# A change to a kernel

A Trainium2 kernel in raw Bass. Each change is traced through the code before it is run; then its result is given, and at the end why.

## The inputs

From the reference program:

~~~python
D_MODEL = 1024
BATCH = 1
SEQ = 1024
DEPTH = 2
HEAD_DIM = 64
A_HEADS = D_MODEL // 4 // HEAD_DIM
A_WIDTH = A_HEADS * HEAD_DIM
B_HEADS = D_MODEL // 2 // (2 * HEAD_DIM)
B_QK = B_HEADS * 2 * HEAD_DIM
B_V = B_HEADS * 2 * HEAD_DIM
C_WIDTH = D_MODEL // 4
MIX_WIDTH = A_WIDTH + B_V + C_WIDTH
IN_COLS = 3 * A_WIDTH + 2 * B_QK + B_V + 3 * C_WIDTH
SPLITS = (A_WIDTH, 2 * A_WIDTH, 3 * A_WIDTH,
          3 * A_WIDTH + B_QK, 3 * A_WIDTH + 2 * B_QK, 3 * A_WIDTH + 2 * B_QK + B_V,
          3 * A_WIDTH + 2 * B_QK + B_V + C_WIDTH, 3 * A_WIDTH + 2 * B_QK + B_V + 2 * C_WIDTH)
DILATED_PATTERNS = ((128, 1), (512, 4), (2048, 16))
Q_BLOCK = 128
CONV_WIDTH = 3
D_FF = ((8 * D_MODEL // 3 + 127) // 128) * 128
ROPE_THETA = 500000.0
ROPE_FRACTION = 4
NORM_EPS = 1e-6
SUBLN_EPS = 1e-5
kernel_name = "hybrid_dilated_diffattn_shortconv_block"
_drawn_inputs = setup_inputs
def setup_inputs(seed: int = 0) -> dict:
    key = jax.random.key(seed)
    ks = jax.random.split(key, 16)
    def nrm(k, shape, scale):
        return jax.random.normal(k, shape, jnp.float32) * scale
    return {
        "x": nrm(ks[0], (BATCH, SEQ, D_MODEL), 1.0),
        "positions": jnp.tile(jnp.arange(SEQ, dtype=jnp.int32)[None, :], (BATCH, 1)),
        "norm_mix_g": 1.0 + nrm(ks[1], (DEPTH, D_MODEL), 0.05),
        "w_in": nrm(ks[2], (DEPTH, D_MODEL, IN_COLS), D_MODEL ** -0.5),
        "lambda_q1": nrm(ks[3], (DEPTH, HEAD_DIM), 0.1),
        "lambda_k1": nrm(ks[4], (DEPTH, HEAD_DIM), 0.1),
        "lambda_q2": nrm(ks[5], (DEPTH, HEAD_DIM), 0.1),
        "lambda_k2": nrm(ks[6], (DEPTH, HEAD_DIM), 0.1),
        "subln_g": 1.0 + nrm(ks[7], (DEPTH, 2 * HEAD_DIM), 0.05),
        "conv_mix_w": nrm(ks[8], (DEPTH, CONV_WIDTH, C_WIDTH), CONV_WIDTH ** -0.5),
        "w_out": nrm(ks[9], (DEPTH, MIX_WIDTH, D_MODEL), MIX_WIDTH ** -0.5),
        "norm_ffn_g": 1.0 + nrm(ks[10], (DEPTH, D_MODEL), 0.05),
        "w_up": nrm(ks[11], (DEPTH, D_MODEL, 2 * D_FF), D_MODEL ** -0.5),
        "conv_ffn_w": nrm(ks[12], (DEPTH, CONV_WIDTH, D_FF), CONV_WIDTH ** -0.5),
        "w_down": nrm(ks[13], (DEPTH, D_FF, D_MODEL), D_FF ** -0.5),
        "final_g": 1.0 + nrm(ks[14], (D_MODEL,), 0.05),
    }
def setup_inputs(seed=0):
    import zlib
    import numpy as np
    out = dict(_drawn_inputs(seed))
    spreads = {}
    factors = {}
    for name, (base, spread) in spreads.items():
        noise = np.random.default_rng([zlib.crc32(name.encode()), seed]).standard_normal(out[name].shape)
        drawn = base * np.exp(spread * noise) if base else spread * noise
        out[name] = __import__('jax').numpy.asarray(drawn.astype(out[name].dtype))
    for name, factor in factors.items():
        out[name] = (out[name] * factor).astype(out[name].dtype)
    return out
~~~

## The kernel

This version passes the check below. Parts that the changes do not touch are left out, as marked.

~~~python
import math
from contextlib import ExitStack
import numpy as np
import concourse.bass as bass
import concourse.mybir as mybir
P = 128
D_MODEL = 1024
SEQ = 1024
DEPTH = 2
HEAD_DIM = 64
A_UNITS = D_MODEL // 4 // P
B_UNITS = D_MODEL // 2 // P
C_UNITS = D_MODEL // 4 // P
D_FF = ((8 * D_MODEL // 3 + 127) // 128) * 128
F_TILES = D_FF // P
KT = D_MODEL // P
QB = SEQ // P
HALF = 512
TAPS = 3
# ... lines 20 to 24 left out
NORM_EPS, SUBLN_EPS = 1e-6, 1e-5
# ... lines 26 to 28 left out
ATTENDING = A_UNITS + B_UNITS
LAYER_TILES = 4 * MIX_UNITS + 3 * F_TILES
# ... lines 31 to 36 stand in the diff
V_SUBLN_SCALED = V_NEG_LAM + 1
LAY = V_SUBLN_SCALED + 1
V_FFN_G, V_NEXT_G = LAY, LAY + KT
V_SUBLN = V_NEXT_G + KT
# ... lines 41 to 63 left out
EARLY, OPENED = (0, 1, 2), (3, 4)
LATE = (5, 6, 7)
NARROW = "narrow"
OUT_TILES = EARLY + OPENED + (NARROW,) + LATE
OUT_ORDER = OPENED + EARLY + LATE
# ... lines 69 to 81 left out
def weight_plan():
    plan, halves, downs = [], 0, 0
    for layer in range(DEPTH):
# ... lines 85 to 90 left out
        for f in range(F_TILES):
            for up in range(2):
                halves += 2
                plan.append((layer, "tile", hidden_tile(f, up), "halves", halves + (2 if f + up == 0 else 0)))
# ... lines 95 to 101 stand in the diff
    def __init__(self):
        self.count = {}
# ... lines 104 to 106 left out
def build(nc, x_t, positions, stream, vectors, first_g, rope, identity, causal, dilation, out_t):
# ... lines 108 to 112 left out
    with ctx:
        def sbuf(name, shape, dtype=f32):
            return ctx.enter_context(nc.sbuf_tensor(name, shape, dtype))
        def sem(name):
            return ctx.enter_context(nc.semaphore(name))
        h = sbuf("h", [P, KT, SEQ])
        x_hi = sbuf("x_hi", [P, KT, SEQ], f32r)
        x_lo = sbuf("x_lo", [P, KT, SEQ], f32r)
# ... lines 121 to 123 left out
        q_split = sbuf("q_split", [P, 2, SEQ], f32r)
        k_twice = sbuf("k_twice", [P, 2, SEQ], f32r)
        k_lo = sbuf("k_lo", [P, 2, SEQ], f32r)
        v_cur = sbuf("v_cur", [P, QB, P])
        q_next, k_next = sbuf("q_next", [P, SEQ]), sbuf("k_next", [P, SEQ])
# ... lines 129 to 131 left out
        rstd_all = sbuf("rstd_all", [P, SEQ])
        padded = sbuf("padded", [P, TAPS - 1 + SEQ])
        cos_t, sin_t = sbuf("cos_t", [P, SEQ]), sbuf("sin_t", [P, SEQ])
        eye, ones = sbuf("eye", [P, P]), sbuf("ones", [P, P])
# ... lines 136 to 138 left out
        gain = sbuf("gain", [P, KT])
        neg_top = sbuf("neg_top", [P, 2, 2])
        total_share = sbuf("total_share", [P, 2, 2, 2])
        total, share = total_share[:, 0, :, :], total_share[:, 1, :, :]
        head_sums = sbuf("head_sums", [P, QB])
        factor = sbuf("factor", [P, 2])
        rs = sbuf("rs", [P, 3, QB])
        ps = ctx.enter_context(nc.psum_tensor("ps", [P, 8, HALF], f32))
        mix_hi, mix_lo = q_split[:, 0, :], q_split[:, 1, :]
        shuffled, gated_x, gated_b = h[:, 5, :], h[:, 4, :], h[:, 5, :]
        turn_by = heads[:, 5, 0:2]
        lam, lam_exp = heads[:, 6, 0:2 * DEPTH], heads[:, 7, 0:2 * DEPTH]
        place, angle, turns = (v_cur[:, n, :] for n in range(3))
        sine, cosine = heads[:, 0, :], heads[:, 1, :]
        squares = (q_next[:, :], k_next[:, :], v_next[:, :], v_cur[:, :, :].rearrange("p b d -> p (b d)"),
                   padded[:, TAPS - 1:], prob[:, 0, 1, :], prob[:, 1, 0, :], prob[:, 1, 1, :])
        diagonal = prob[:, 0, 0, :]
        turned_groups = (padded[:, TAPS - 1:TAPS - 1 + HALF], padded[:, TAPS - 1 + HALF:])
        low, high = slice(0, HEAD_DIM), slice(HEAD_DIM, P)
        halves_of_t = (slice(0, HALF), slice(HALF, SEQ))
        def bank(b, n=1):
            return ps[:, b:b + n, :].rearrange("p b t -> p (b t)")
        PROJ, SCORE, TURNED, HEAD = 0, 2, 6, 7
# ... lines 162 to 170 stand in the diff
        stage_free = sem("stage_free")
        w_ready = sem("w_ready")
        pool_seq = sem("pool_seq")
# ... lines 174 to 180 stand in the diff
        angle_ready, tables_free = sem("angle_ready"), sem("tables_free")
        dve_seq, act_seq = sem("dve_seq"), sem("act_seq")
# ... lines 183 to 189 stand in the diff
        v_turned, v_kept = sem("v_turned"), sem("v_kept")
        score_done, top_done = sem("score_done"), sem("top_done")
        exp_done, share_ready, prob_ready = sem("exp_done"), sem("share_ready"), sem("prob_ready")
        turned_done, turned_out = sem("turned_done"), sem("turned_out")
        head_done, head_out = sem("head_done"), sem("head_out")
        heads_ready, heads_turned, mix_kept = sem("heads_ready"), sem("heads_turned"), sem("mix_kept")
        conv_done = sem("conv_done")
        mix_by_pool, mix_hi_done, mix_lo_done = sem("mix_by_pool"), sem("mix_hi_done"), sem("mix_lo_done")
        final_hi, final_lo = sem("final_hi"), sem("final_lo")
# ... lines 199 to 204 stand in the diff
            return (layer * ATTENDING + u) * QB + i
        def group_count(layer, u, i):
            per_unit = [sum(len(groups(n, v < A_UNITS)) for n in range(QB)) for v in range(ATTENDING)]
# ... lines 208 to 211 left out
        def _(sp):
            sp.dma_start(vec[:, :, :].rearrange("p l v -> p (l v)"), vectors).then_inc(vectors_in, 16)
            def load(n):
                layer, kind, which, _, _ = plan[n]
# ... lines 216 to 224 left out
                else:
# ... lines 226 to 228 left out
                    sp.dma_start(rows[:, 0:some, :],
                                 stream[first:first + 4 * some - 3:4, :, columns].rearrange("u p n -> p u n"))\
                      .then_inc(stage_full[s], 16)
                    sp.dma_start(rows[:, some, :], stream[base + out_rows_tile(some), :, columns])\
# ... lines 233 to 239 stand in the diff
                    if m in SPLIT_BY_POOL:
                        sp.wait_ge(mix_by_pool, layer * len(SPLIT_BY_POOL) + m + 1)
                    elif m != FINAL:
                        sp.wait_ge(mix_lo_done, layer * 4 + n - len(SPLIT_BY_POOL) + 1)
                    else:
                        sp.wait_ge(conv_done, (layer + 1) * C_UNITS)
# ... lines 246 to 248 left out
            for layer in range(DEPTH):
# ... lines 250 to 254 left out
                for _ in range(PROJECTED // 2):
                    load(n)
                    n += 1
                load_h(layer)
# ... lines 259 to 268 stand in the diff
            used = {"halves": half_done, "downs": down_done}
            tile = [0]
            def split():
                n = tile[0]
                tile[0] += 1
                s, kind = n % W_SLOTS, plan[n][1]
                wide = slice(0, P * len(EARLY) if kind == NARROW else D_MODEL)
                pool.wait_ge(stage_full[s], seen(stage_full[s], 32 if kind == "out" else 16))
                if n >= W_SLOTS:
                    _, _, _, by, count = plan[n - W_SLOTS]
                    pool.wait_ge(used[by], count)
                pool.tensor_copy(w_hi[:, s, wide], stage[:, s, wide]).then_inc(pool_seq, 1)
                pool.wait_ge(pool_seq, seen(pool_seq))
                pool.tensor_tensor(w_lo[:, s, wide], stage[:, s, wide], w_hi[:, s, wide].bitcast(f32), ALU.subtract)\
                    .then_inc(pool_seq, 1)
# ... lines 284 to 306 stand in the diff
                pool.wait_ge(pool_seq, seen(pool_seq))
# ... lines 308 to 314 stand in the diff
                for m in SPLIT_BY_POOL:
                    split_mix(layer, m)
                for _ in range(len(OUT_TILES) - 1):
                    split()
# ... lines 319 to 326 stand in the diff
            tile, half, down_tiles, turned = [0], [0], [0], [0]
            held, pair_held = {}, {}
            def next_tile():
                n = tile[0]
                tile[0] += 1
                return n
            def ready(n):
                pe.wait_ge(w_ready, n + 1)
                return n % W_SLOTS
            def take_bank(b):
                if b in held:
                    pe.wait_ge(evac_done, held[b] + 1)
            def half_ends(b, instruction):
                instruction.then_inc(half_done, 1)
                held[b] = half[0]
                half[0] += 1
            def three_pass(out, s, w, hi, lo, start, stop):
# ... lines 344 to 371 stand in the diff
                        ended = three_pass(bank(DOWN + 2 * pair + t), s, slice(m * P, (m + 1) * P),
                                           mix_hi[:, halves_of_t[t]], mix_lo[:, halves_of_t[t]], True, True)
# ... lines 374 to 418 stand in the diff
                    if g:
                        pe.wait_ge(top_done, 2 * (g - 1) + 2 - j)
                    for n in range(0, keys, HALF):
                        wide = min(HALF, keys - n)
                        out = ps[:, SCORE + 2 * j + n // HALF, 0:wide]
                        pe.matmul(out, q_split[:, j, queries], k_twice[:, j, n:n + wide], start=True, stop=False)
                        ended = pe.matmul(out, q_split[:, j, queries], k_lo[:, j, n:n + wide], start=False, stop=True)
                    ended.then_inc(score_done, 1)
            def turn_group(g, i, dilated, layer, u, n):
                j, b0, blocks = groups(i, dilated)[n]
# ... lines 429 to 434 left out
                for b in range(blocks):
                    ended = pe.transpose(ps[:, TURNED, b * P:(b + 1) * P], prob[:, g % 2, j, (b0 + b) * P:(b0 + b + 1) * P],
# ... lines 437 to 439 left out
            def attend_group(g, i, dilated, layer, u, n):
# ... lines 441 to 446 left out
                for b in range(b0, b0 + blocks):
                    ended = pe.matmul(ps[:, HEAD, at:at + wide], turned_groups[count % 2][:, (b - b0) * P:(b - b0 + 1) * P],
                                      v_cur[:, b, dims], start=b == 0, stop=b == i)
                return ended
            def turn_v():
                for b in range(QB):
                    ended = pe.transpose(ps[:, IDLE[b // 4], (b % 4) * P:(b % 4 + 1) * P],
                                         v_next[:, b * P:(b + 1) * P], eye[:, :])
                ended.then_inc(v_turned, 1)
            def turn_heads(layer, u):
                if u < A_UNITS:
                    pe.wait_ge(head_out, 2 * (step_of(layer, u, QB - 1) + 1))
                else:
                    pe.wait_ge(heads_ready, layer * B_UNITS + u - A_UNITS + 1)
                for b in range(QB):
                    ended = pe.transpose(ps[:, IDLE[b // 4], (b % 4) * P:(b % 4 + 1) * P], heads[:, b, :], eye[:, :])
# ... lines 463 to 473 stand in the diff
                    for i in range(QB):
# ... lines 475 to 511 left out
            def out_projection(layer):
# ... lines 513 to 527 left out
                banks = [b for m in OPENED for b in OPEN_BANKS[m]]
# ... lines 529 to 535 left out
                for m in LATE:
                    n = next_tile()
                    ready(n)
                    for t in range(2):
                        take_bank(PROJ + t)
# ... lines 541 to 602 stand in the diff
                act.activation(turned_groups[turned[0] % 2][:, 0:size], ps[:, TURNED, 0:size], ACT.Copy)\
# ... lines 604 to 610 left out
            def keep_mix(layer, u):
                act.wait_ge(heads_turned, seen(heads_turned))
                by = 1.0 if u < A_UNITS else gain_of(layer, V_SUBLN_SCALED, 0)
# ... lines 614 to 687 left out
            def conv_center(out, tap):
                act.wait_ge(gate_ready, seen(gate_ready))
                act.activation(out, padded[:, TAPS - 1:], ACT.Copy, scale=tap).then_inc(gate_used, 1)
            def hidden(layer, f):
                conv_center(k_next[:, :], gain_of(layer, V_CONV_FFN + TAPS * f, 2))
                act.wait_ge(conv_ready, seen(conv_ready))
                act.activation(k_next[:, :], k_next[:, :], ACT.Silu).then_inc(silu_done, 1)
                act.wait_ge(value_ready, seen(value_ready))
                act.activation(mix_hi, k_next[:, :], ACT.Copy).then_inc(hi_ready, 1)
# ... lines 697 to 704 stand in the diff
            act.wait_ge(angle_ready, seen(angle_ready))
# ... lines 706 to 709 left out
            act.activation(lam_exp[:, :], ps[:, TURNED, 0:2 * DEPTH], ACT.Exp).then_inc(lam_exped, 1)
# ... lines 711 to 713 left out
            for head in (0, HEAD_DIM):
# ... lines 715 to 728 stand in the diff
            half, adds = [0], [0]
            def evacuate(t, out, b):
                dve.wait_ge(half_done, half[0] + 1)
                dve.tensor_tensor(out[:, halves_of_t[t]], bank(b), rstd_all[:, halves_of_t[t]], ALU.mult)\
                   .then_inc(evac_done, 1)
                half[0] += 1
            def add_out(layer, m, t, b):
                dve.wait_ge(h_back[m], 16 * (layer + 1))
                dve.wait_ge(half_done, half[0] + 1)
# ... lines 738 to 755 stand in the diff
                   .then_inc(dve_seq, 1)
                dve.wait_ge(dve_seq, seen(dve_seq))
                dve.tensor_scalar(y.bitcast(i32), y.bitcast(i32), -1.0, float(0x5F3759DF), ALU.mult, ALU.add)\
                   .then_inc(dve_seq, 1)
                dve.wait_ge(dve_seq, seen(dve_seq))
                for _ in range(3):
                    dve.scalar_tensor_tensor(t, y, -0.5, y, ALU.mult, ALU.mult).then_inc(dve_seq, 1)
                    dve.wait_ge(dve_seq, seen(dve_seq))
                    dve.tensor_tensor(t, t, mean, ALU.mult).then_inc(dve_seq, 1)
                    dve.wait_ge(dve_seq, seen(dve_seq))
# ... lines 766 to 782 stand in the diff
                dve.wait_ge(evac_done, half[0])
                dve.stream_shuffle(shuffled, x[:, :], swap).then_inc(dve_seq, 1)
                dve.wait_ge(dve_seq, seen(dve_seq))
                dve.tensor_tensor(shuffled, shuffled, sin_t[:, :], ALU.mult).then_inc(dve_seq, 1)
                dve.tensor_tensor(x[:, :], x[:, :], cos_t[:, :], ALU.mult).then_inc(dve_seq, 1)
                dve.wait_ge(dve_seq, seen(dve_seq, 2))
                dve.tensor_tensor(x[:, :], x[:, :], shuffled, ALU.add).then_inc(next_ready, 1)
# ... lines 790 to 860 left out
            def evacuate_projection(layer, u, i):
# ... lines 862 to 873 left out
                        dve.wait_ge(h_saved[4], 16 * layer)
# ... lines 875 to 882 stand in the diff
                else:
                    dve.wait_ge(tables_in, 16 * 4)
                rotate(q_next)
                evacuate(0, v_next[:, :], PROJ)
# ... lines 887 to 934 left out
            def out_projection(layer):
# ... lines 936 to 941 left out
                banks = [b for m in OPENED for b in OPEN_BANKS[m]]
                for n, m in enumerate(OPENED):
                    for t in range(2):
                        add_out(layer, m, t, banks[2 * n + t])
                for n, m in enumerate(EARLY):
                    for t in range(2):
                        add_out(layer, m, t, banks[(2 * n + t) % 4])
# ... lines 949 to 957 stand in the diff
                for back in (1, 2):
                    tap = gain_of(layer, V_CONV_FFN + TAPS * f, TAPS - 1 - back)
                    dve.scalar_tensor_tensor(k_next[:, :], padded[:, TAPS - 1 - back:TAPS - 1 - back + SEQ], tap,
# ... lines 961 to 978 stand in the diff
            dve.wait_ge(dve_seq, seen(dve_seq))
# ... lines 980 to 1018 left out
            for layer in range(DEPTH):
# ... lines 1020 to 1023 left out
                dve.tensor_tensor(vec[:, layer, c], vec[:, layer, c],
                                  vec[:, layer, V_LAM_INIT:V_LAM_INIT + 1], ALU.subtract).then_inc(dve_seq, 1)
                dve.wait_ge(dve_seq, seen(dve_seq))
                dve.tensor_tensor(vec[:, layer, V_SUBLN_SCALED:V_SUBLN_SCALED + 1],
                                  vec[:, layer, V_SUBLN:V_SUBLN + 1],
                                  vec[:, layer, V_ONE_LESS:V_ONE_LESS + 1], ALU.mult).then_inc(dve_seq, 1)
                dve.wait_ge(dve_seq, seen(dve_seq))
            dve.memset(k_lo[:, :, :].bitcast(f32), 0.0).then_inc(dve_seq, 1)
# ... lines 1032 to 1054 stand in the diff
    def projection(w, c):
        return w[:, c:c + P].reshape(KT, P, P).transpose(1, 0, 2).reshape(P, KT * P)
# ... lines 1057 to 1062 left out
    tiles = []
    for layer in range(DEPTH):
# ... lines 1065 to 1091 left out
    for layer in range(DEPTH):
# ... lines 1093 to 1121 left out
    out = nc.dram_tensor("out_t", (D_MODEL, SEQ), mybir.dt.float32, kind="ExternalOutput").ap()
# ... lines 1123 to 1125 left out
~~~

## The check

Each version is built for the chip and then run in the instruction-level simulator with its race detector on. The run must end, and the outputs must be finite and agree with the reference within bounds. A version can fail by a data race, a semaphore race, a deadlock, NaN or inf, wrong values, a read of memory that it has not written, or a refusal by the build. The simulator fills memory that was never written with NaN and refuses most reads of bytes that still belong to an earlier tile.

## Change 1, to the kernel above

~~~diff
--- before.py
+++ after.py
@@ -31,6 +31,8 @@
 TILES = DEPTH * LAYER_TILES
 W_SLOTS = 2
 DOWN_PAIRS = 3
+ADDS = (F_TILES + 1) * KT
+OUT_BY_DVE, OUT_BY_POOL = (0, 1, 2, 3, 4), (5, 6, 7)
 V_CONV_MIX = 0
 V_CONV_FFN = V_CONV_MIX + TAPS * C_UNITS
 V_NEG_LAM = V_CONV_FFN + TAPS * F_TILES
@@ -95,7 +97,7 @@
             if f:
                 downs += KT
                 plan.append((layer, "tile", down_tile(f - 1), "downs", downs))
-        downs += KT
+        downs += 2 * KT
         plan.append((layer, "tile", down_tile(F_TILES - 1), "downs", downs))
     return plan
 class Seen:
@@ -162,9 +164,13 @@
         DOWN = SCORE
         SPARE = SCORE + 2
         IDLE = (SCORE + 1, SCORE + 3)
+        LAST_DOWN = (SCORE, SCORE + 1, TURNED, HEAD)
+        SUMS = (HEAD, TURNED)
         OPEN_BANKS = {OPENED[0]: (PROJ, PROJ + 1), OPENED[1]: (SCORE, SCORE + 2)}
         def groups(i, dilated):
             return [(j, b, min(4, i + 1 - b)) for j in ((1, 0) if dilated else (0,)) for b in range(0, i + 1, 4)]
+        def half_added(layer, m, t):
+            return (layer + 1) * ADDS - (2 - t) * KT + m + 1
         def gain_of(layer, column, m):
             return vec[:, layer, column + m:column + m + 1]
         stage_full = [sem(f"stage_full{s}") for s in range(W_SLOTS)]
@@ -174,7 +180,7 @@
         vectors_in, gain_in = sem("vectors_in"), sem("gain_in")
         eye_in, masks_in = sem("eye_in"), sem("masks_in")
         pos_in, tables_in = sem("pos_in"), sem("tables_in")
-        x_in = [sem(f"x_in{m}") for m in range(KT)]
+        x_in = [[sem(f"x_in{t}_{m}") for m in range(KT)] for t in range(2)]
         h_saved = [sem(f"h_saved{m}") for m in range(KT)]
         h_back = [sem(f"h_back{m}") for m in range(KT)]
         lam_ready, lam_summed, lam_exped = sem("lam_ready"), sem("lam_summed"), sem("lam_exped")
@@ -183,7 +189,7 @@
         x_hi_ready, x_lo_ready = sem("x_hi_ready"), sem("x_lo_ready")
         half_done, evac_done = sem("half_done"), sem("evac_done")
         down_done, add_done = sem("down_done"), sem("add_done")
-        squares_ready, pairs_ready = sem("squares_ready"), sem("pairs_ready")
+        squares_ready, pairs_ready = [sem(f"squares_ready{t}") for t in range(2)], sem("pairs_ready")
         partial_ready, sum_done = sem("partial_ready"), sem("sum_done")
         diag_ready, spread_done, rstd_ready = sem("diag_ready"), sem("spread_done"), sem("rstd_ready")
         next_ready, hi_kept, cur_ready = sem("next_ready"), sem("hi_kept"), sem("cur_ready")
@@ -199,6 +205,7 @@
         value_ready, hi_ready, mix_ready = sem("value_ready"), sem("hi_ready"), sem("mix_ready")
         gate_ready, gate_used = sem("gate_ready"), sem("gate_used")
         conv_ready, silu_done = sem("conv_ready"), sem("silu_done")
+        out_scaled, out_by_pool = sem("out_scaled"), sem("out_by_pool")
         out_ready, out_done = sem("out_ready"), sem("out_done")
         block = ctx.enter_context(nc.Block())
         def step_of(layer, u, i):
@@ -233,7 +240,7 @@
                       .then_inc(stage_full[s], 16)
             def save_h(layer):
                 for m in range(KT):
-                    sp.wait_ge(add_done, (layer * F_TILES - 1) * KT + m + 1)
+                    sp.wait_ge(add_done, half_added(layer - 1, m, 1))
                     sp.dma_start(saved_h[m * P:(m + 1) * P, :], h[:, m, :]).then_inc(h_saved[m], 16)
             def load_h(layer):
                 for n, m in enumerate(MIX_ORDER + (FINAL,)):
@@ -259,10 +266,15 @@
                 for _ in range(len(OUT_TILES) - 2 + 3 * F_TILES):
                     load(n)
                     n += 1
-            for m in range(KT):
-                sp.wait_ge(out_ready, m + 1)
-                sp.dma_start(out_t[m * P:(m + 1) * P, :], h[:, m, :]).then_inc(out_done, 16)
-            sp.wait_ge(out_done, 16 * KT)
+            for t in range(2):
+                for m in range(KT):
+                    if m in OUT_BY_POOL:
+                        sp.wait_ge(out_by_pool, len(OUT_BY_POOL) * t + OUT_BY_POOL.index(m) + 1)
+                    else:
+                        sp.wait_ge(out_ready, len(OUT_BY_DVE) * t + OUT_BY_DVE.index(m) + 1)
+                    sp.dma_start(out_t[m * P:(m + 1) * P, halves_of_t[t]], h[:, m, halves_of_t[t]])\
+                      .then_inc(out_done, 16)
+            sp.wait_ge(out_done, 2 * 16 * KT)
         @block.gpsimd
         def _(pool):
             seen = Seen()
@@ -284,23 +296,27 @@
                 pool.wait_ge(pool_seq, seen(pool_seq))
                 pool.sem_inc(w_ready, 1)
                 pool.sem_inc(stage_free, 1)
-            def add_squares(m, other):
-                pool.tensor_tensor(squares[m], squares[m], squares[other], ALU.add).then_inc(pool_seq, 1)
+            def add_squares(t, m, other):
+                part = halves_of_t[t]
+                pool.tensor_tensor(squares[m][:, part], squares[m][:, part], squares[other][:, part], ALU.add)\
+                    .then_inc(pool_seq, 1)
                 pool.wait_ge(pool_seq, seen(pool_seq))
-            def start_sums():
+            def start_sums(t):
                 for m in (0, 2, 4):
-                    pool.wait_ge(squares_ready, seen(squares_ready, 2))
-                    add_squares(m, m + 1)
-            def end_sums():
-                pool.wait_ge(squares_ready, seen(squares_ready, 2))
-                add_squares(6, 7)
-                add_squares(0, 2)
+                    pool.wait_ge(squares_ready[t], seen(squares_ready[t], 2))
+                    add_squares(t, m, m + 1)
+            def end_sums(t):
+                pool.wait_ge(squares_ready[t], seen(squares_ready[t], 2))
+                add_squares(t, 6, 7)
+                add_squares(t, 0, 2)
                 pool.sem_inc(pairs_ready, 1)
             def sums_and_splits():
                 split()
-                start_sums()
+                start_sums(0)
                 split()
-                end_sums()
+                end_sums(0)
+                start_sums(1)
+                end_sums(1)
             def split_mix(layer, m):
                 pool.wait_ge(mix_kept, 2 * (layer * FINAL + m + 1))
                 pool.tensor_copy(x_hi[:, m, :], h[:, m, :]).then_inc(pool_seq, 1)
@@ -308,7 +324,14 @@
                 pool.tensor_tensor(x_lo[:, m, :], h[:, m, :], x_hi[:, m, :].bitcast(f32), ALU.subtract)\
                     .then_inc(mix_by_pool, 1)
             for layer in range(DEPTH):
-                sums_and_splits()
+                if layer:
+                    sums_and_splits()
+                else:
+                    split()
+                    split()
+                    for t in range(2):
+                        start_sums(t)
+                        end_sums(t)
                 for _ in range(len(PROJECTIONS) - 2 + 1):
                     split()
                 pool.wait_ge(half_done, layer * LAYER_HALVES + PROJECTED)
@@ -319,8 +342,15 @@
                 sums_and_splits()
                 for _ in range(3 * F_TILES - 2):
                     split()
-            start_sums()
-            end_sums()
+            for t in range(2):
+                start_sums(t)
+                end_sums(t)
+            pool.wait_ge(out_scaled, len(OUT_BY_POOL))
+            for t in range(2):
+                pool.wait_ge(rstd_ready, 4 * DEPTH + t + 1)
+                for m in OUT_BY_POOL:
+                    part = h[:, m, halves_of_t[t]]
+                    pool.tensor_tensor(part, part, rstd_all[:, halves_of_t[t]], ALU.mult).then_inc(out_by_pool, 1)
         @block.tensor
         def _(pe):
             seen = Seen()
@@ -344,28 +374,30 @@
                 pe.matmul(out, w_hi[:, s, w], hi, start=start, stop=False)
                 pe.matmul(out, w_hi[:, s, w], lo, start=False, stop=False)
                 return pe.matmul(out, w_lo[:, s, w], hi, start=False, stop=stop)
-            def project_half(n, t, b):
+            def project_half(n, t, b, spreading=False):
                 s = ready(n)
                 take_bank(b)
                 for k in range(KT):
+                    if spreading and k == KT // 2:
+                        spread(1)
                     ended = three_pass(bank(b), s, slice(k * P, (k + 1) * P), x_hi[:, k, halves_of_t[t]],
                                        x_lo[:, k, halves_of_t[t]], k == 0, k == KT - 1)
                 half_ends(b, ended)
-            def project():
+            def project(spreading=False):
                 n = next_tile()
-                for t in range(2):
-                    project_half(n, t, PROJ + t)
+                project_half(n, 0, PROJ, spreading)
+                project_half(n, 1, PROJ + 1)
             def out_rows(n, t, b, units, start, stop):
                 s = n % W_SLOTS
                 for u in units:
                     ended = three_pass(bank(b), s, slice(u * P, (u + 1) * P), x_hi[:, u, halves_of_t[t]],
                                        x_lo[:, u, halves_of_t[t]], start and u == units[0], stop and u == units[-1])
                 return ended
-            def down(pairs=DOWN_PAIRS):
+            def down():
                 s = ready(next_tile())
                 pe.wait_ge(mix_ready, seen(mix_ready))
                 for m in range(KT):
-                    pair = m % pairs
+                    pair = m % DOWN_PAIRS
                     if pair in pair_held:
                         pe.wait_ge(add_done, pair_held[pair] + 1)
                     for t in range(2):
@@ -374,45 +406,51 @@
                     ended.then_inc(down_done, 1)
                     pair_held[pair] = down_tiles[0]
                     down_tiles[0] += 1
-            def sum_squares():
+            def last_down(layer):
+                s = ready(next_tile())
+                pe.wait_ge(mix_ready, seen(mix_ready))
+                for n in range(2 * KT):
+                    t, m = n // KT, n % KT
+                    pe.wait_ge(add_done, half_added(layer, 0, 0) - 1 + max(0, n - len(LAST_DOWN) + 1))
+                    three_pass(bank(LAST_DOWN[n % len(LAST_DOWN)]), s, slice(m * P, (m + 1) * P),
+                               mix_hi[:, halves_of_t[t]], mix_lo[:, halves_of_t[t]], True, True).then_inc(down_done, 1)
+            def sum_squares(t):
                 pe.wait_ge(partial_ready, seen(partial_ready))
-                for b in range(QB):
-                    ended = pe.matmul(ps[:, HEAD, b:b + 1], squares[0][:, b * P:(b + 1) * P], ones[:, 0:1],
+                for b in range(QB // 2):
+                    block_of_t = slice(t * HALF + b * P, t * HALF + (b + 1) * P)
+                    ended = pe.matmul(ps[:, SUMS[t], b:b + 1], squares[0][:, block_of_t], ones[:, 0:1],
                                       start=True, stop=True)
                 ended.then_inc(sum_done, 1)
-            def spread():
+            def spread(t):
                 pe.wait_ge(diag_ready, seen(diag_ready))
-                for t in range(2):
-                    ended = pe.matmul(bank(SCORE + t), ones[:, :], diagonal[:, halves_of_t[t]], start=True, stop=True)
-                ended.then_inc(spread_done, 1)
+                pe.matmul(bank(SCORE + t), ones[:, :], diagonal[:, halves_of_t[t]], start=True, stop=True)\
+                  .then_inc(spread_done, 1)
             def start_normed(order):
                 tiles = (next_tile(), next_tile())
-                banks = (PROJ, SPARE)
                 for t in range(2):
                     take_bank(PROJ + t)
-                for n, first_bank in zip(tiles, banks):
-                    s = ready(n)
-                    for k in order:
-                        w = slice(k * P, (k + 1) * P)
-                        if n == tiles[0]:
-                            pe.wait_ge(x_hi_ready, seen(x_hi_ready))
-                        for t in range(2):
+                    for n, first_bank in zip(tiles, (PROJ, SPARE)):
+                        s = ready(n)
+                        for k in order:
+                            w = slice(k * P, (k + 1) * P)
+                            if n == tiles[0]:
+                                pe.wait_ge(x_hi_ready, seen(x_hi_ready))
                             pe.matmul(bank(first_bank + t), w_hi[:, s, w], x_hi[:, k, halves_of_t[t]],
                                       start=k == order[0], stop=False)
                             pe.matmul(bank(first_bank + t), w_lo[:, s, w], x_hi[:, k, halves_of_t[t]],
                                       start=False, stop=False)
-                sum_squares()
-                for n, first_bank in zip(tiles, banks):
-                    for k in order:
-                        w = slice(k * P, (k + 1) * P)
-                        if n == tiles[0]:
-                            pe.wait_ge(x_lo_ready, seen(x_lo_ready))
-                        for t in range(2):
+                        if t and n == tiles[0]:
+                            spread(0)
+                    for n, first_bank in zip(tiles, (PROJ, SPARE)):
+                        for k in order:
+                            w = slice(k * P, (k + 1) * P)
+                            if n == tiles[0]:
+                                pe.wait_ge(x_lo_ready, seen(x_lo_ready))
                             ended = pe.matmul(bank(first_bank + t), w_hi[:, n % W_SLOTS, w],
                                               x_lo[:, k, halves_of_t[t]], start=False, stop=k == order[-1])
-                            if k == order[-1]:
-                                half_ends(first_bank + t, ended)
-                spread()
+                        half_ends(first_bank + t, ended)
+                        if n == tiles[0]:
+                            sum_squares(t)
             def scores(g, i):
                 keys, queries = (i + 1) * P, slice(i * P, (i + 1) * P)
                 for j in (1, 0):
@@ -463,11 +501,12 @@
                 ended.then_inc(heads_turned, 1)
             def attention(layer):
                 first_half = layer * LAYER_HALVES
-                project()
+                project(spreading=True)
                 project()
                 for u in range(ATTENDING):
                     dilated = u < A_UNITS
                     if u == 0:
+                        pe.wait_ge(eye_in, 16)
                         pe.wait_ge(cur_ready, layer * ATTENDING + 1)
                         pe.wait_ge(hi_kept, 4 * (layer * ATTENDING + 1))
                         scores(step_of(layer, 0, 0), 0)
@@ -541,62 +580,62 @@
                         half_ends(PROJ + t, out_rows(n, t, PROJ + t, tuple(range(MIX_UNITS)), True, True))
             pe.wait_ge(lam_ready, seen(lam_ready))
             pe.matmul(ps[:, TURNED, 0:2 * DEPTH], ones[:, :], lam[:, :], start=True, stop=True).then_inc(lam_summed, 1)
-            pe.wait_ge(eye_in, 16)
             for layer in range(DEPTH):
                 start_normed(tuple(range(KT)))
                 attention(layer)
                 out_projection(layer)
                 start_normed(OUT_ORDER)
-                project()
+                project(spreading=True)
                 project()
                 down()
                 for _ in range(F_TILES - 2):
                     project()
                     project()
                     down()
-                down(pairs=2)
-            sum_squares()
-            spread()
+                last_down(layer)
+            for t in range(2):
+                sum_squares(t)
+                spread(t)
         @block.scalar
         def _(act):
             seen = Seen()
             turned = [0]
-            def head_tile(m, by):
-                act.activation(x_hi[:, m, :], h[:, m, :], ACT.Copy, scale=by).then_inc(x_hi_ready, 1)
-            def square_tile(p, m):
-                act.activation(squares[p], h[:, m, :], ACT.Square).then_inc(squares_ready, 1)
-            def keep_rstd():
+            def head_tile(m, t, by):
+                act.activation(x_hi[:, m, halves_of_t[t]], h[:, m, halves_of_t[t]], ACT.Copy, scale=by)\
+                   .then_inc(x_hi_ready, 1)
+            def square_tile(p, m, t):
+                act.activation(squares[p][:, halves_of_t[t]], h[:, m, halves_of_t[t]], ACT.Square)\
+                   .then_inc(squares_ready[t], 1)
+            def keep_rstd(t):
                 act.wait_ge(spread_done, seen(spread_done))
-                act.activation(rstd_all[:, :], bank(SCORE, 2), ACT.Copy).then_inc(rstd_ready, 1)
+                act.activation(rstd_all[:, halves_of_t[t]], bank(SCORE + t), ACT.Copy).then_inc(rstd_ready, 1)
             def prepare_loaded():
-                for m in range(KT):
-                    act.wait_ge(x_in[m], 16)
-                    square_tile(m, m)
-                    if KT // 2 <= m < KT - 1:
-                        head_tile(m - KT // 2, gain[:, m - KT // 2:m - KT // 2 + 1])
-                for m in range(KT // 2 - 1, KT):
-                    head_tile(m, gain[:, m:m + 1])
+                for t in range(2):
+                    for m in range(KT):
+                        act.wait_ge(x_in[t][m], 16)
+                        head_tile(m, t, gain[:, m:m + 1])
+                        square_tile(m, m, t)
             def prepare_ffn(layer):
                 done = layer * LAYER_HALVES + PROJECTED + OUT_EARLY
+                last = OUT_ORDER[-1]
                 for p, m in enumerate(OUT_ORDER[:-1]):
-                    act.wait_ge(evac_done, done + 2 * p + 2)
-                    square_tile(p, m)
-                act.wait_ge(half_done, done + 2 * KT)
-                for m in OUT_ORDER[:3]:
-                    head_tile(m, gain_of(layer, V_FFN_G, m))
-                act.wait_ge(evac_done, done + 2 * KT)
-                square_tile(KT - 1, OUT_ORDER[-1])
-                for m in OUT_ORDER[3:]:
-                    head_tile(m, gain_of(layer, V_FFN_G, m))
+                    for t in range(2):
+                        act.wait_ge(evac_done, done + 2 * p + t + 1)
+                        square_tile(p, m, t)
+                for t in range(2):
+                    act.wait_ge(half_done, done + 2 * KT - 1 + t)
+                    for m in OUT_ORDER[:-1]:
+                        head_tile(m, t, gain_of(layer, V_FFN_G, m))
+                    act.wait_ge(evac_done, done + 2 * KT - 1 + t)
+                    head_tile(last, t, gain_of(layer, V_FFN_G, last))
+                    square_tile(KT - 1, last, t)
             def prepare_next(layer):
-                done = ((layer + 1) * F_TILES - 1) * KT
-                for m in range(KT):
-                    act.wait_ge(add_done, done + m + 1)
-                    square_tile(m, m)
-                    if KT // 2 <= m < KT - 1:
-                        head_tile(m - KT // 2, gain_of(layer, V_NEXT_G, m - KT // 2))
-                for m in range(KT // 2 - 1, KT):
-                    head_tile(m, gain_of(layer, V_NEXT_G, m))
+                for t in range(2):
+                    for m in range(KT):
+                        act.wait_ge(add_done, half_added(layer, m, t))
+                        square_tile(m, m, t)
+                        if layer < DEPTH - 1:
+                            head_tile(m, t, gain_of(layer, V_NEXT_G, m))
             def keep_turned(g, i, dilated, n):
                 size = groups(i, dilated)[n][2] * P
                 act.wait_ge(turned_done, turned[0] + 1)
@@ -697,8 +736,10 @@
             act.dma_start(place.bitcast(i32), positions).then_inc(pos_in, 16)
             act.dma_start(turn_by[:, :], rope).then_inc(pos_in, 16)
             act.dma_start(gain[:, :], first_g).then_inc(gain_in, 16)
-            for m in range(KT):
-                act.dma_start(h[:, m, :], x_t[m * P:(m + 1) * P, :]).then_inc(x_in[m], 16)
+            for t in range(2):
+                for m in range(KT):
+                    act.dma_start(h[:, m, halves_of_t[t]], x_t[m * P:(m + 1) * P, halves_of_t[t]])\
+                       .then_inc(x_in[t][m], 16)
             act.dma_start(eye[:, :], identity).then_inc(eye_in, 16)
             act.dma_start(causal_mask[:, :], causal).then_inc(masks_in, 16)
             act.dma_start(dilated_mask[:, :], dilation).then_inc(masks_in, 16)
@@ -715,14 +756,20 @@
                 for table, source in ((sin_t, sine), (cos_t, cosine)):
                     act.dma_start(table[head:head + ROPE_DIMS, :], source).then_inc(tables_in, 16)
             for layer in range(DEPTH):
-                keep_rstd()
+                keep_rstd(0)
+                keep_rstd(1)
                 attention(layer)
                 prepare_ffn(layer)
-                keep_rstd()
+                keep_rstd(0)
+                keep_rstd(1)
                 for f in range(F_TILES):
                     hidden(layer, f)
                 prepare_next(layer)
-            keep_rstd()
+            for m in OUT_BY_POOL:
+                act.activation(h[:, m, :], h[:, m, :], ACT.Copy, scale=gain_of(DEPTH - 1, V_NEXT_G, m))\
+                   .then_inc(out_scaled, 1)
+            keep_rstd(0)
+            keep_rstd(1)
         @block.vector
         def _(dve):
             seen = Seen()
@@ -738,18 +785,27 @@
                 dve.tensor_tensor(h[:, m, halves_of_t[t]], bank(b), h[:, m, halves_of_t[t]], ALU.add)\
                    .then_inc(evac_done, 1)
                 half[0] += 1
-            def absorb(order, g_of):
+            def absorb(t, order, g_of):
                 for m in order:
                     dve.wait_ge(x_hi_ready, seen(x_hi_ready))
-                    dve.scalar_tensor_tensor(x_lo[:, m, :], h[:, m, :], g_of(m), x_hi[:, m, :].bitcast(f32),
+                    dve.scalar_tensor_tensor(x_lo[:, m, halves_of_t[t]], h[:, m, halves_of_t[t]], g_of(m),
+                                             x_hi[:, m, halves_of_t[t]].bitcast(f32),
                                              ALU.mult, ALU.subtract).then_inc(x_lo_ready, 1)
-            def add_down(m, pairs=DOWN_PAIRS):
+            def add_down(m):
                 dve.wait_ge(down_done, adds[0] + 1)
-                dve.tensor_tensor(h[:, m, :], bank(DOWN + 2 * (m % pairs), 2), h[:, m, :], ALU.add)\
+                dve.tensor_tensor(h[:, m, :], bank(DOWN + 2 * (m % DOWN_PAIRS), 2), h[:, m, :], ALU.add)\
                    .then_inc(add_done, 1)
                 adds[0] += 1
-            def rsqrt(sums, width, eps):
-                mean, y, t = rs[:, 0, :], rs[:, 1, :], rs[:, 2, :]
+            def add_last_down():
+                dve.wait_ge(add_done, adds[0])
+                for n in range(2 * KT):
+                    t, m = n // KT, n % KT
+                    dve.wait_ge(down_done, adds[0] + 1)
+                    dve.tensor_tensor(h[:, m, halves_of_t[t]], bank(LAST_DOWN[n % len(LAST_DOWN)]),
+                                      h[:, m, halves_of_t[t]], ALU.add).then_inc(add_done, 1)
+                    adds[0] += 1
+            def rsqrt(sums, width, eps, many=QB):
+                mean, y, t = rs[:, 0, 0:many], rs[:, 1, 0:many], rs[:, 2, 0:many]
                 dve.tensor_scalar(mean, sums, 1.0 / width, eps, ALU.mult, ALU.add).then_inc(dve_seq, 1)
                 dve.wait_ge(dve_seq, seen(dve_seq))
                 dve.tensor_scalar(y.bitcast(i32), mean.bitcast(i32), 1, None, ALU.arith_shift_right)\
@@ -766,17 +822,31 @@
                     dve.scalar_tensor_tensor(y, t, 1.5, y, ALU.add, ALU.mult).then_inc(dve_seq, 1)
                     dve.wait_ge(dve_seq, seen(dve_seq))
                 return y
-            def start_norm():
+            def partial(t):
+                part = halves_of_t[t]
                 dve.wait_ge(pairs_ready, seen(pairs_ready))
-                dve.tensor_tensor(squares[4], squares[4], squares[6], ALU.add).then_inc(dve_seq, 1)
+                dve.tensor_tensor(squares[4][:, part], squares[4][:, part], squares[6][:, part], ALU.add)\
+                   .then_inc(dve_seq, 1)
                 dve.wait_ge(dve_seq, seen(dve_seq))
-                dve.tensor_tensor(squares[0], squares[0], squares[4], ALU.add).then_inc(partial_ready, 1)
+                dve.tensor_tensor(squares[0][:, part], squares[0][:, part], squares[4][:, part], ALU.add)\
+                   .then_inc(partial_ready, 1)
+            def roots(t):
                 dve.wait_ge(sum_done, seen(sum_done))
-                y = rsqrt(ps[:, HEAD, 0:QB], D_MODEL, NORM_EPS)
-                blocks = [P, QB, P]
-                dve.tensor_tensor(diagonal.rearrange("p (b q) -> p b q", q=P),
+                y = rsqrt(ps[:, SUMS[t], 0:QB // 2], D_MODEL, NORM_EPS, QB // 2)
+                blocks = [P, QB // 2, P]
+                dve.tensor_tensor(diagonal[:, halves_of_t[t]].rearrange("p (b q) -> p b q", q=P),
                                   eye[:, :].unsqueeze(1).broadcast_to(blocks), y.unsqueeze(2).broadcast_to(blocks),
                                   ALU.mult).then_inc(diag_ready, 1)
+            def start_norm(order, g_of):
+                absorb(0, order, g_of)
+                partial(0)
+                absorb(1, order, g_of)
+                dve.wait_ge(eye_in, 16)
+                roots(0)
+                partial(1)
+                dve.wait_ge(rstd_ready, seen(rstd_ready))
+            def end_norm():
+                roots(1)
                 dve.wait_ge(rstd_ready, seen(rstd_ready))
             def rotate(x):
                 swap = [p ^ (ROPE_DIMS // 2) for p in range(32)]
@@ -875,8 +945,10 @@
                 evacuate(i % 2, out, PROJ + i % 2)
             def attention(layer):
                 attended = layer * ATTENDING
-                for out, first_bank in ((q_next[:, :], PROJ), (k_next[:, :], SPARE)):
-                    for t in range(2):
+                for t in range(2):
+                    if t:
+                        end_norm()
+                    for out, first_bank in ((q_next[:, :], PROJ), (k_next[:, :], SPARE)):
                         evacuate(t, out, first_bank + t)
                 if layer:
                     dve.wait_ge(h_saved[5], 16 * layer)
@@ -949,9 +1021,7 @@
                 for m in LATE:
                     for t in range(2):
                         add_out(layer, m, t, PROJ + t)
-            def hidden(layer, f):
-                for t in range(2):
-                    evacuate(t, padded[:, TAPS - 1:], PROJ + t)
+            def convolve_gates(layer, f):
                 dve.wait_ge(evac_done, half[0])
                 dve.sem_inc(gate_ready, 1)
                 dve.wait_ge(gate_used, seen(gate_used))
@@ -961,18 +1031,42 @@
                                              k_next[:, :], ALU.mult, ALU.add).then_inc(dve_seq, 1)
                     dve.wait_ge(dve_seq, seen(dve_seq))
                 dve.sem_inc(conv_ready, 1)
-                for t in range(2):
-                    evacuate(t, q_next[:, :], (SPARE if f == 0 else PROJ) + t)
-                if f:
-                    for m in range(KT):
-                        add_down(m)
+            def value():
                 dve.wait_ge(silu_done, seen(silu_done))
                 dve.wait_ge(evac_done, half[0])
                 dve.tensor_tensor(k_next[:, :], k_next[:, :], q_next[:, :], ALU.mult).then_inc(dve_seq, 1)
                 dve.wait_ge(dve_seq, seen(dve_seq))
                 dve.sem_inc(value_ready, 1)
+            def value_rest():
                 dve.wait_ge(hi_ready, seen(hi_ready))
                 dve.tensor_tensor(mix_lo, k_next[:, :], mix_hi.bitcast(f32), ALU.subtract).then_inc(mix_ready, 1)
+            def hidden(layer, f):
+                gate, up = padded[:, TAPS - 1:], q_next[:, :]
+                if f:
+                    for t in range(2):
+                        evacuate(t, gate, PROJ + t)
+                    convolve_gates(layer, f)
+                    for t in range(2):
+                        evacuate(t, up, PROJ + t)
+                else:
+                    for t in range(2):
+                        if t:
+                            end_norm()
+                        evacuate(t, gate, PROJ + t)
+                        evacuate(t, up, SPARE + t)
+                    convolve_gates(layer, f)
+                if f < F_TILES - 1:
+                    if f:
+                        for m in range(KT):
+                            add_down(m)
+                    value()
+                    value_rest()
+                else:
+                    value()
+                    for m in range(KT):
+                        if m == 2:
+                            value_rest()
+                        add_down(m)
             dve.memset(ones[:, :], 1.0).then_inc(dve_seq, 1)
             dve.wait_ge(dve_seq, seen(dve_seq))
             dve.memset(padded[:, 0:TAPS - 1], 0.0).then_inc(dve_seq, 1)
@@ -1032,23 +1126,24 @@
             dve.wait_ge(dve_seq, seen(dve_seq))
             for layer in range(DEPTH):
                 if layer == 0:
-                    absorb(range(KT), lambda m: gain[:, m:m + 1])
+                    start_norm(range(KT), lambda m: gain[:, m:m + 1])
                 else:
-                    absorb(range(KT), lambda m: gain_of(layer - 1, V_NEXT_G, m))
-                dve.wait_ge(eye_in, 16)
-                start_norm()
+                    start_norm(range(KT), lambda m: gain_of(layer - 1, V_NEXT_G, m))
                 attention(layer)
                 out_projection(layer)
-                absorb(OUT_ORDER, lambda m: gain_of(layer, V_FFN_G, m))
-                start_norm()
+                start_norm(OUT_ORDER, lambda m: gain_of(layer, V_FFN_G, m))
                 for f in range(F_TILES):
                     hidden(layer, f)
-                for m in range(KT):
-                    add_down(m, 2)
-            start_norm()
-            for m in range(KT):
-                dve.scalar_tensor_tensor(h[:, m, :], h[:, m, :], gain_of(DEPTH - 1, V_NEXT_G, m),
-                                         rstd_all[:, :], ALU.mult, ALU.mult).then_inc(out_ready, 1)
+                add_last_down()
+            for t in range(2):
+                partial(t)
+                roots(t)
+            for t in range(2):
+                dve.wait_ge(rstd_ready, seen(rstd_ready))
+                for m in OUT_BY_DVE:
+                    dve.scalar_tensor_tensor(h[:, m, halves_of_t[t]], h[:, m, halves_of_t[t]],
+                                             gain_of(DEPTH - 1, V_NEXT_G, m), rstd_all[:, halves_of_t[t]],
+                                             ALU.mult, ALU.mult).then_inc(out_ready, 1)
 def by_feature(a):
     return np.reshape(a, (-1, P)).T
 def weight_stream(w_in, w_out, w_up, w_down):
~~~

### Trace

1. The diff in order.
- Constants: `ADDS = (F_TILES + 1) * KT`, `OUT_BY_DVE`, `OUT_BY_POOL`.
- `weight_plan`: the last down tile of a layer counts `2 * KT`.
- Banks: `LAST_DOWN` = (2, 3, 6, 7), `SUMS` = (7, 6); new `half_added`.
- Semaphores: `x_in` and `squares_ready` per half; new `out_scaled`, `out_by_pool`.
- SP: `save_h` waits on `half_added(layer - 1, m, 1)`; the output goes out by halves.
- Pool: squares summed per half; final multiply of h tiles 5 to 7.
- PE: `start_normed`, `sum_squares`, `spread` per half; `project(spreading)`; `down` loses its argument; new `last_down`; `eye_in` wait moved.
- ACT: head, square and rstd work per half; h 5 to 7 scaled at the end.
- DVE: `absorb`, `partial`, `roots`, `start_norm`, `end_norm` per half; `add_last_down`; `hidden` reordered; final multiply of h tiles 0 to 4.

2. Counts. D_FF = (2730 + 127) // 128 * 128 = 2816, so F_TILES = 22 and ADDS = 23 * 8 = 184. DVE `hidden` calls `add_down` eight times for f = 1..21, which is 168 increments of `add_done`; `add_last_down` gives 16 more. The sum is 184 per layer. `down_done` also rises by 168 + 16, which matches `downs += 2 * KT` in the plan.

3. `half_added(0, 0, 0)` = 184 - 16 + 1 = 169, `half_added(0, 7, 0)` = 176, `half_added(0, 7, 1)` = 184. `save_h` for layer 1 waits on 177..184, each the second half of its tile. These match the add order `t, m = n // KT, n % KT`.

4. Norm start, can it lock? PE at t = 0 consumes 8 `x_hi_ready`, then 8 `x_lo_ready`, ends bank 0, and `sum_squares(0)` waits on `partial_ready`. DVE runs `absorb(0)`, then `partial(0)`, which needs `pairs_ready` from Pool; Pool needs the first-half squares, which ACT gives without waiting on PE's work of this norm. ACT goes on with the second half, so `absorb(1)` passes. PE at t = 1 runs the hi pass and then `spread(0)`, which needs `diag_ready` from `roots(0)`; that needs only `sum_done` 1. DVE then runs `partial(1)` and waits on `rstd_ready`. No cycle.

5. `end_norm`: `roots(1)` needs `sum_done` 2, issued after the t = 1 half of the first tile. `spread(1)` sits at k = 4 of the next `project_half`. That call first does `take_bank(PROJ)`, which needs the evacuation of bank 0, and DVE does that before `end_norm`. PE ends halves in the order banks 0, 4, 1, 5, and both `attention` and `hidden` at f = 0 evacuate 0, 4, then 1, 5. For the feed-forward part, the slot count of the first tile is `halves + 2`, thus 4 halves, so its weights outlast the split order. The attention counterpart in the plan is left out.

6. Final phase. `rstd_ready` rises four times a layer, so 8 before the end; Pool waits on 9 and 10, which are `keep_rstd(0)` and `keep_rstd(1)`. Pool touches only h and `rstd_all`, both SBUF, so the ban on GpSimd in PSUM is kept. ACT scales h 5 to 7 before `out_scaled` reaches 3, after its own squares of them. DVE takes the other five tiles. SP waits on `5 * t + index + 1` and `3 * t + index + 1`, in the order issued. This closes.

7. `last_down` in layer 0. Entry waits on `add_done` at 184 - 16 = 168, so all six banks of the earlier pairs are drained. n = 3 still waits on 168; n = 4 reuses bank 2 and waits on 169, the add of n = 0; n = 15 reuses bank 7 and waits on 180, the add of n = 11. The lag is exactly four banks. This closes.

8. Does the ordinary `down` still count right in layer 1? Its guard is `pe.wait_ge(add_done, pair_held[pair] + 1)`, with `pair_held[pair] = down_tiles[0]` and `down_tiles[0] += 1`. In layer 0 the down tiles are 0..167 and the adds are 1..168, so the guard is right: at m = 3 of the first `down`, `pair_held[0]` = 0 and the wait is 1.

9. `last_down` is printed whole. It does `.then_inc(down_done, 1)` sixteen times, and DVE adds 16 to `add_done`, but no line in it changes `down_tiles` or `pair_held`. The replaced `down(pairs=2)` did advance `down_tiles` by the number of adds that followed it. So PE enters layer 1 with `down_tiles[0]` = 168 while `add_done` ends layer 0 at 184.

10. First `down` of layer 1 by hand. m = 0: pair 0, banks 2 and 3, old hold 166, wait 167, passes; it then sets `pair_held[0]` = 168. m = 1 and m = 2 set 169 and 170. m = 3: pair 0 again, wait 169. The add that drains m = 0 of this layer is `add_done` 185. The semaphore stands at 184 already, so the wait is met before DVE has read banks 2 and 3. m = 4 waits on 170 instead of 186, m = 5 on 171 instead of 187.

11. Does anything else hold m = 3 back? `ready` and `mix_ready` are waited on once, before m = 0. DVE reads by `bank(DOWN + 2 * (m % DOWN_PAIRS), 2)` after `down_done` reaches 185 for m = 0; that orders the read after the write of m = 0, not before the write of m = 3. PE issues m = 3 with `start=True` into bank 2 straight behind m = 2. Later downs do not heal it: the lag stays 16, two whole down groups, and the adds of the current group are always above the awaited value.

12. Consequence. PE writes banks 2 and 3 while DVE may be reading them, on the same quadrants. The Trainium skill's PSUM page says that two engines on one bank and quadrant at once raise a collision and are not arbitrated, and that guarding is by bank. The values could also be lost, because tile 3 overwrites tile 0's product, but the unordered pair is met with it or before it.

13. Could something else fail earlier, in layer 0 or the start of layer 1? The start of layer 1 writes SPARE banks 4 and 5, drained by add 168, which `last_down` awaited. Its sums go to banks 7 and 6 after `partial_ready`, which DVE issues behind `add_last_down` and the waits of `absorb`. No earlier break shows.

14. Weighing. One fault is found, on every schedule: the `add_done` target in `down` is 16 too low in layer 1, so PE's write for m = 3 has no order against DVE's read for m = 0. Nothing blocks, since the waits are too weak rather than too strong. The forecast is a data race on PSUM banks 2 and 3 in the first `down` of layer 1.

Verdict before the run: it fails with a data race (chance of passing: 4 in 100).

### Result

The version failed with a data race.

~~~text
RaceCondition: Single-core race (core 0)
WRITE(q_split) without proper synchronization with prior op READ(q_split) which is PE instruction #5604, but this WRITE is only synchronized with PE instructions through #5589.
Prior Instruction I-8958 :  PE Matmult out=[dt.float32@ps_set+3072:[[4096, 128], [1, 512]]] in=[dt.float32r@q_split_set:[[2048, 128], [1, 512]], dt.float32r@w_lo_set+1280:[[2048, 128], [1, 128]]] start_tensor_calc=False stop_tensor_calc=True tile_size=(128, 128) tile_position=(0, 0) 
Current Instruction I-16766 : ACT Activation wait:S[value_ready]>=22 out=[dt.float32r@q_split_set:[[2048, 128], [1, 1024]]] in=[dt.float32@k_next_set:[[1024, 128], [1, 1024]], 0, 1, 0] func=ActivationFunctionType.Copy  update:S[hi_ready]++1
~~~

## Trying a fix

ACT's 22nd mix_hi write (layer 0, f = 21) meets PE #5604. Offset 3072 is bank 6 and w_lo+1280 is slot 1, m = 2: the down of f = 20, still reading q_split. ACT is synchronized only through #5589. Before the change, DVE's eight add_down calls preceded value_ready; the else branch of hidden now calls value() first. mix_lo has the same slip: value_rest() at m == 2 precedes the reads of m = 3..7. ACT must await all earlier downs, layer * ADDS + f * KT, which leaves the early product in place. PE's m = 7 awaits the add of m = 4, so value_rest() must move past m = 4. Separately, last_down leaves down_tiles 16 short, as step 9 found.

~~~diff
--- before.py
+++ after.py
@@ -415,4 +415,5 @@
                     three_pass(bank(LAST_DOWN[n % len(LAST_DOWN)]), s, slice(m * P, (m + 1) * P),
                                mix_hi[:, halves_of_t[t]], mix_lo[:, halves_of_t[t]], True, True).then_inc(down_done, 1)
+                down_tiles[0] += 2 * KT
             def sum_squares(t):
                 pe.wait_ge(partial_ready, seen(partial_ready))
@@ -733,4 +734,5 @@
                 act.activation(k_next[:, :], k_next[:, :], ACT.Silu).then_inc(silu_done, 1)
                 act.wait_ge(value_ready, seen(value_ready))
+                act.wait_ge(down_done, layer * ADDS + f * KT)
                 act.activation(mix_hi, k_next[:, :], ACT.Copy).then_inc(hi_ready, 1)
             act.dma_start(place.bitcast(i32), positions).then_inc(pos_in, 16)
@@ -1065,5 +1067,5 @@
                     value()
                     for m in range(KT):
-                        if m == 2:
+                        if m == KT - 1:
                             value_rest()
                         add_down(m)
~~~

At f = 21 of layer 0 ACT waits for down_done 168, so every PE read of q_split is finished; hi_ready carries that order to the mix_lo write. No cycle arises: DVE makes adds 0 to 6 before awaiting hi_ready, and PE needs only add 4 for m = 7. Layer 1 starts at down_tiles 184, so m = 3 awaits 185. The main risk is a further hazard in the halved norms or the left-out lines. Chance of passing: 80 in 100.

The patched version failed with a data race.

~~~text
RaceCondition: Single-core race (core 0)
WRITE(h) without proper synchronization with prior op READ(h) which is Activation instruction #983, but this WRITE is only synchronized with Activation instructions through #977.
Prior Instruction I-17725 : ACT Activation wait:S[add_done]>=358 out=[dt.float32@prob_set+1024:[[4096, 128], [1, 512]]] in=[dt.float32@h_set+5120:[[8192, 128], [1, 512]], 0, 1, 0] func=ActivationFunctionType.Square  update:S[squares_ready0]++1
Current Instruction I-17746 : ACT Activation out=[dt.float32@h_set+5120:[[8192, 128], [1, 1024]]] in=[dt.float32@h_set+5120:[[8192, 128], [1, 1024]], 0, dt.float32@vec_set+184:[[194, 128], [1, 1]], 0] func=ActivationFunctionType.Copy  update:S[out_scaled]++1
~~~

### A second try, on top of the first

The first race is gone: the run reached the end of layer 1, and this hidden one shows. ACT #983 is the Square of h tile 5, first half (h+5120 = 5 * SEQ; half_added(1, 5, 0) = 358). The writer is the change's new in-place scaling of h[:, 5, :], the first of OUT_BY_POOL. Issue order on ACT, on which step 6 leaned, does not prove that the Square has finished reading; the write is synchronized only through #977, likely the last mix_hi copy, reached through add_done. Tiles 6 and 7 and the second halves have the same slip. ACT must await its squares: each squares_ready[t] rises by KT per norm, over 2 * DEPTH + 1 norms, so 40. Waiting once before the loop covers all three tiles.

~~~diff
--- before.py
+++ after.py
@@ -768,4 +768,6 @@
                     hidden(layer, f)
                 prepare_next(layer)
+            for t in range(2):
+                act.wait_ge(squares_ready[t], (2 * DEPTH + 1) * KT)
             for m in OUT_BY_POOL:
                 act.activation(h[:, m, :], h[:, m, :], ACT.Copy, scale=gain_of(DEPTH - 1, V_NEXT_G, m))\
~~~

Both waits are met by ACT's own earlier Squares: prepare_loaded gives 8 per half, prepare_ffn 16 and prepare_next 16 over two layers, in all 40. No other engine is needed, so no deadlock follows, and no later increment exists. Pool's later multiply is ordered by out_scaled, and DVE's final writes come after pairs_ready of both halves. What remains is a possible hazard in the last multiply or the output transfers, which this run had not yet checked. Chance of passing: 88 in 100.

The patched version passed the check.

The run confirms that ACT's two waits remove the reported overwrite and that nothing blocks; the patched version was not run on a chip. The patch cures both races. One range in the first try is too short: `value_rest()` at `m == 2` stands behind the adds of m = 0 and 1 only, so the reads of m = 2..7, not just 3..7, were not ordered before the `mix_lo` write. It gives up the overlap of the last `mix_hi` copy and of `value_rest()` with the down of f = 20, while the early multiply stays. No run tested the `down_tiles` hunk alone, so that hunk is not proven.

## Why change 1 failed

A write must be ordered after every earlier read of its bytes. The rule comes from the messages. Before the change, the waits on `down_done` in `add_down`, ahead of the multiply, gave that order for f = 21 as for f = 1 to 20.

The second message applies the rule within one engine: between two compute instructions of ACT, issue order alone does not count as the end of an earlier read. Before the change, DVE did the final scaling, behind Pool's sums, which had waited for the squares.

The Trainium skill's architecture page calls unsynchronised concurrent access to the same memory a real hazard, so the first race matters on a chip as well.

The trace in hindsight. The verdict was reached by a wrong cause: steps 9 to 14 name PSUM banks 2 and 3 in layer 1, while the message names `q_split` in layer 0. Step 13 is false: "No earlier break shows". Step 14's "One fault is found" left it out. Step 1 noted `hidden` reordered, but no later step followed `value()` against PE's reads. Step 6's "This closes" is false as well: the in-place scaling had no wait on the squares.

The `down_tiles` shortfall of 16 stands by the code: m = 3 of layer 1's first `down` waits on 169 where 185 is needed. It was not run by itself. The patched version lacks it, through `down_tiles[0] += 2 * KT`. The first result does not test it, since that run stopped in layer 0, and both later runs already had the line.

To carry over. When a change moves a producer's signal ahead of the drain waits in a software-pipelined loop, check which waits used to show that the previous iteration's readers of the same buffer had finished. When it moves an in-place write to another engine, check the same for that engine's own earlier reads.
